# A change to a kernel

A Trainium2 kernel in Tile. Each change is traced through the code before it is run; then its result is given, and at the end why.

## The inputs

From the reference program:

~~~python
D_MODEL = 1024
BATCH = 1
SEQ = 1024
DEPTH = 1
DEC_BATCH = 8
DEC_SEQ = 8
PAST_LEN = 512
PAGE_SIZE = 128
N_BRANCH = 4
MIX_W = D_MODEL // 4
SB_HEADS = 4
SB_HD = MIX_W // SB_HEADS
SB_BLOCK = 128
SB_BIAS_INIT = -7.0
CONV_W = 3
RW_HD = 64
RW_HEADS = MIX_W // RW_HD
RW_DECAY_LORA = 32
RW_A_LORA = 32
RW_G_LORA = 64
RW_COLS = 3 * MIX_W + RW_DECAY_LORA + RW_A_LORA + RW_G_LORA
RW_GN_EPS = 64e-5
CHUNK = 128
SGU_GROUPS = 4
SGU_GD = MIX_W // SGU_GROUPS
N_MEM = 256
X_HEADS = 4
X_HD = D_MODEL // X_HEADS
D_FF = 4 * D_MODEL
ALPHA = (2 * DEPTH) ** 0.25
BETA = (8 * DEPTH) ** -0.25
LN_EPS = 1e-5
OFF_B = 3 * MIX_W
OFF_C = 6 * MIX_W
OFF_D = OFF_C + RW_COLS
IN_COLS = OFF_D + 2 * MIX_W
kernel_name = 'stickbreak_conv_rwkv7_sgu_hybrid_step'
~~~

The reference program's inputs, by name, type and shape:

~~~text
x_prompt: float32 [1, 1024, 1024]
x_sample: float32 [8, 8, 1024]
mem_prompt: float32 [1, 256, 1024]
cache_k: float32 [1, 40, 128, 4, 64]
cache_v: float32 [1, 40, 128, 4, 64]
page_table: int32 [8, 4]
cache_mem_k: float32 [1, 8, 256, 4, 256]
cache_mem_v: float32 [1, 8, 256, 4, 256]
state_conv: float32 [1, 8, 2, 256]
state_wkv: float32 [1, 8, 4, 64, 64]
state_shift: float32 [1, 8, 896]
w_in: float32 [1, 1024, 2944]
sb_bias: float32 [1, 4]
w_gate: float32 [1, 1024, 4096]
b_gate: float32 [1, 4096]
w_branch: float32 [1, 4, 256, 1024]
w_o: float32 [1, 1024, 1024]
conv_w: float32 [1, 3, 256]
rw_mu: float32 [1, 896]
rw_w0: float32 [1, 256]
rw_w2: float32 [1, 32, 256]
rw_a0: float32 [1, 256]
rw_a2: float32 [1, 32, 256]
rw_g2: float32 [1, 64, 256]
rw_kk: float32 [1, 256]
rw_ka: float32 [1, 256]
rw_rk: float32 [1, 4, 64]
rw_gn_g: float32 [1, 256]
rw_gn_b: float32 [1, 256]
sgu_ln_g: float32 [1, 256]
sgu_ln_b: float32 [1, 256]
sgu_ws: float32 [1, 4, 128, 128]
sgu_b: float32 [1, 4, 128]
w_mq: float32 [1, 1024, 1024]
w_mk: float32 [1, 1024, 1024]
w_mv: float32 [1, 1024, 1024]
w_mo: float32 [1, 1024, 1024]
w_up: float32 [1, 1024, 4096]
w_down: float32 [1, 4096, 1024]
ln1_g: float32 [1, 1024]
ln1_b: float32 [1, 1024]
ln2_g: float32 [1, 1024]
ln2_b: float32 [1, 1024]
ln3_g: float32 [1, 1024]
ln3_b: float32 [1, 1024]
~~~

## The kernel

This version passes the check below. Parts that the changes do not touch are left out, as marked.

~~~python
from contextlib import ExitStack
import numpy as np
import concourse.bass as bass
import concourse.tile as tile
from concourse import mybir
F32 = mybir.dt.float32
F32R = mybir.dt.float32r
I32 = mybir.dt.int32
AF = mybir.ActivationFunctionType
ALU = mybir.AluOpType
AX = mybir.AxisListType
PSUM = bass.MemoryType.PSUM
DRAM = bass.MemoryType.DRAM
T = 1088
NP = 1024
CH = ((0, 384), (384, 384), (768, 320))
DEC = float(np.exp(-0.5))
ALPHA = float(2.0 ** 0.25)
C_BG, C_CONV, C_MU, C_W0, C_A0, C_KK, C_KA, C_RK, C_GNG, C_GNB, C_SB = 0, 32, 38, 45, 47, 49, 51, 53, 55, 57, 59
NVEC = 63
CTEMPS = 7
ABUFS = 4
EARLY, LATE = (1, 3), (2, 0)
HR = (slice(0, 64), slice(64, 128))
# ... lines 25 to 30 stand in the diff
        self.ctx, self.tc, self.nc, self.I, self.O, self.dbg = ctx, tc, tc.nc, I, O, dbg
        self.wk2 = False
    def pool(self, name, bufs=1, **kw):
        if kw.get("space") is not DRAM:
            kw["reuse_waits"] = "tile"
        return self.tc.tile_pool(name=name, bufs=bufs, **kw)
    def g(self, name, shape=None, pool=None, dtype=F32):
        return (pool or self.gp).tile(shape or [128, 1152], dtype, name=name, tag="g")
    def mm_ps(self, name="mm"):
        self.mmi += 1
        return self.mmp[self.mmi % len(self.mmp)].tile([128, 512], F32, name=name, tag="mm")
    def wk_ps(self, name="wk", tag="wk"):
        return self.psw.tile([128, 512], F32, name=name, tag=tag, bufs=2 if tag == "wk" and self.wk2 else None)
    def act_tables(self, *after):
        ld = self.nc.scalar.preload_act_table_set("natural_log_exp_and_others")
        for a in after:
            self.tc.add_manual_dep(ld.ins, a.ins.name, mybir.DependencyInfo(mybir.DependencyClass.NoSync, mybir.DependencyReason.DATA),
                                   reason="the functions before it are in another set")
    def split_w(self, src, eng=None, pool=None):
        nc = self.nc
        if pool:
            ph, pl = pool
        else:
            self.wi += 1
            ph, pl = self.wp[self.wi % len(self.wp)]
        raw = self.wraw.tile([128, 1024], F32, name="wraw", tag="raw")
        nc.sync.dma_start(raw, src)
        hi = ph.tile([128, 1024], F32R, name="whi", tag="hi")
        lo = pl.tile([128, 1024], F32R, name="wlo", tag="lo")
        nc.scalar.copy(hi, raw)
        (eng or self.lo_eng).tensor_sub(lo, raw, hi.bitcast(F32))
        return hi, lo
    def gemm_b(self, ps, n, w, x, kts=8, first=True, last=True):
        nc = self.nc
        steps = []
        for kt in range(kts):
            (wh, wl), (xh, xl) = w(kt), x(kt)
            steps += [(wh, xh), (wh, xl), (wl, xh)]
        for i, (a, b) in enumerate(steps):
            nc.tensor.matmul(ps[:, :n], a, b, start=first and i == 0, stop=last and i == len(steps) - 1)
    def gemm_a(self, ps, n, t, act, w, kts=8):
        nc = self.nc
        steps = []
        for kt in range(kts):
            ah, al = act(kt, t)
            wh, wl = w(kt)
            steps += [(ah, wh), (ah, wl)] if t == 8 else [(ah, wh), (al, wh), (ah, wl)]
        for i, (a, b) in enumerate(steps):
            nc.tensor.matmul(ps[:, :n], a, b, start=i == 0, stop=i == len(steps) - 1)
    @staticmethod
    def chunk_act(hi, lo):
        def f(kt, t):
            c, o = (2, 256) if t == 8 else (t // 3, (t % 3) * 128)
            return hi[c][:, kt, o:o + 128], (None if t == 8 else lo[c][:, kt, o:o + 128])
        return f
    def split_act(self, ps, hi, lo, c, kt, off, n):
        nc = self.nc
        nc.scalar.copy(hi[c][:, kt, off:off + n], ps)
        nc.vector.tensor_sub(lo[c][:, kt, off:off + n], ps, hi[c][:, kt, off:off + n].bitcast(F32))
        e = off + n
        if c == 2 and e == 320:
            nc.vector.tensor_copy(hi[2][:, kt, 320:384], lo[2][:, kt, 256:320].bitcast(F32))
    def run(self):
        tc, nc, I, O = self.tc, self.nc, self.I, self.O
# ... lines 95 to 103 left out
        vec = self.vec = const.tile([128, NVEC], F32, name="vec")
        eps = self.eps = const.tile([128, 4], F32, name="eps")
        self.ap = ctx.enter_context(self.pool("act", side="right"))
        self.xhi, self.xlo = self.new_act()
        self.xact = self.chunk_act(self.xhi, self.xlo)
        nc.sync.dma_start(vec, I["vec"])
        nc.sync.dma_start(ident, I["ident"])
        nc.vector.memset(eps[:, 0:1], 1e-5)
        nc.vector.memset(eps[:, 1:2], 64e-5)
        nc.vector.memset(eps[:, 2:3], 1.0)
        self.hC = self.dr.tile([128, 7, 1097], F32, name="hC")
        self.hD = self.dr.tile([128, 9, 512], F32, name="hD")
        self.qk = self.dr.tile([4, 128, T], F32, name="qk")
        self.vA = self.dr.tile([2, 128, 1152], F32, name="vA")
        self.br = [self.dr.tile([2, 128, T], F32, name=f"br{i}") for i in range(4)]
        self.early = {i: self.dr.tile([8, 128, T], F32, name=f"gate{i}") for i in EARLY}
        self.mkv = self.dr.tile([2, 128, 2048], F32, name="mkv")
        self.bonus = self.dr.tile([128, 2, T], F32, name="bonus")
# ... lines 122 to 145 left out
        self.fill(None)
# ... lines 147 to 150 left out
        self.xp = s_m.enter_context(self.pool("mixs", 8))
        self.pw = s_m.enter_context(self.pool("pw"))
        self.sp = s_m.enter_context(self.pool("prod"))
        self.mp = s_m.enter_context(self.pool("brp", 8))
# ... lines 155 to 160 left out
        self.rest(act, w)
    def fill(self, step):
        for _ in range(UNITS[step] if step else 1000):
            if next(self.units, None) is None:
                break
    def fillers(self):
        groups = self.groups()
        load, run = next(groups)
        w = load()
        while run:
            units = run(w)
            yield next(units)
            load, run_next = next(groups, (None, None))
            w = load and load()
            for u in units:
                yield u
            run = run_next
        next(groups, None)
    def groups(self):
        yield from self.h_d()
# ... lines 181 to 192 stand in the diff
                    if m:
                        yield m
            yield None, None
    def load_x(self, c):
        nc, I = self.nc, self.I
        n = CH[c][1]
        for k in range(8):
            rv = self.ct("xraw").rearrange("p r n -> p (r n)")[:, :n]
            nc.sync.dma_start(rv, I[f"x{c}"][:, k, :])
            nc.scalar.copy(self.xhi[c][:, k, :n], rv)
            nc.vector.tensor_sub(self.xlo[c][:, k, :n], rv, self.xhi[c][:, k, :n].bitcast(F32))
        if c == 2:
            nc.vector.tensor_copy(self.xhi[2][:, :, 320:384], self.xlo[2][:, :, 256:320].bitcast(F32))
    def h_tile(self, src, chunks=(0, 1, 2), w=None):
        hi, lo = w or self.split_w(src)
        for c in chunks:
            c0, n = CH[c]
            ps = self.mm_ps()
            self.gemm_b(ps, n, lambda kt: (hi[:, kt * 128:kt * 128 + 128], lo[:, kt * 128:kt * 128 + 128]),
                        lambda kt: (self.xhi[c][:, kt, :n], self.xlo[c][:, kt, :n]))
            yield c, c0, n, ps
    def h_a(self):
        nc, I, O = self.nc, self.I, self.O
        def tile(m):
            def run(w):
                st = self.g("stA", pool=self.db)
                for c, c0, n, ps in self.h_tile(None, w=w):
                    nc.scalar.copy(st[:, c0:c0 + n], ps[:, :n])
                    if c < 2:
                        yield 1
                nc.gpsimd.dma_start(self.qk[m], st[:, :T])
                if m >= 2:
                    nc.gpsimd.dma_start(O["kT"][m - 2], st[:, :T])
                yield 1
            return lambda: self.split_w(I["w_in"][7 + m]), run
        def values(w):
            wv = lambda kt: tuple(a[:, (kt % 4) * 256:(kt % 4) * 256 + 256] for a in w[kt // 4])
            st = [self.g("stv", [128, 9, 128], self.db) for _ in range(2)]
            for t in range(9):
                ps = self.mm_ps()
                self.gemm_a(ps, 256, t, self.xact, wv)
                for pr in range(2):
                    p = ps[:, pr * 128:pr * 128 + 128]
                    if t < 8:
                        nc.scalar.copy(st[pr][:, t, :], p)
                    else:
                        nc.vector.memset(st[pr][64:128, 8, :], 0.0)
                        nc.scalar.copy(st[pr][0:64, 8, :], p[64:128])
# ... lines 241 to 249 left out
        yield lambda: [self.split_w(I["w_v"][j]) for j in range(2)], values
    def sb_chunk(self, ps, w, bias, carry, mask):
        nc = self.nc
        z, e = (self.ab.tile([128, 512], F32, name=x, tag=x) for x in ("z", "e"))
        nc.scalar.activation(z[:, :w], ps, AF.Identity, scale=0.125, bias=bias)
# ... lines 255 to 258 left out
        nc.scalar.activation(e[:, :w], e[:, :w], AF.Exp)
        nc.scalar.activation(e[:, :w], e[:, :w], AF.Ln, bias=self.eps[:, 2:3])
# ... lines 261 to 264 left out
        nc.vector.tensor_tensor_scan(rev, rev, rev, carry if carry is not None else 0.0, op0=ALU.add, op1=ALU.max)
        nc.vector.tensor_sub(z[:, :w], z[:, :w], e[:, :w])
        nc.scalar.activation(z[:, :w], z[:, :w], AF.Exp)
        return z, e
    def branch_a(self, ca):
        nc, I = self.nc, self.I
# ... lines 271 to 276 left out
        nc.vector.tensor_scalar(ptf[:, 0:32], ptf[:, 0:32], 128.0, am[:, 512:513], op0=ALU.mult, op1=ALU.add)
        nc.vector.tensor_scalar(ptf[:, 32:40], ptf[:, 32:40], 32.0, am[:, 513:514], op0=ALU.mult, op1=ALU.add)
# ... lines 279 to 281 left out
        for pr in range(2):
            qs = ca.tile([128, 64], F32, name="qs", tag="qs", bufs=2)
            nc.sync.dma_start(qs, self.qk[pr][:, NP:T])
# ... lines 285 to 290 left out
            nc.sync.dma_start(kv[:, 0:64], self.qk[2 + pr][:, NP:T])
# ... lines 292 to 295 left out
            own.append((qb, kv, qc.rearrange("p s r -> p (s r)")))
        bias = ca.tile([128, 1], F32, name="sbb")
        nc.vector.tensor_mul(bias, self.vec[:, C_SB:C_SB + 1], am[:, 514:515])
        for h in range(1, 4):
            nc.vector.scalar_tensor_tensor(bias, self.vec[:, C_SB + h:C_SB + h + 1], am[:, 514 + h:515 + h], bias, op0=ALU.mult, op1=ALU.add)
        wP = ca.tile([128, 4, 8, 2, 16], F32, name="wP")
        nc.gpsimd.memset(wP, 0.0)
        K, V, Q = {}, {}, {}
        def raw(src, n):
            t = self.ab.tile([128, 512], F32, name="zr", tag="z")[:, :2 * n].rearrange("p (h n) -> p h n", n=n)
            for r in HR:
                nc.sync.dma_start(t[r], src.rearrange("(h e) n -> e h n", h=2))
            return t
        def keys(pr, ob):
            for q in range(2):
                c0 = 512 * ob + 256 * q
                t = raw(self.qk[2 + pr][:, c0:c0 + 256], 256)
                if q == 0:
                    K[pr, ob] = [self.gp.tile([128, 512], F32R, name="k2", tag="k2", bufs=6) for _ in range(2)]
                h = self.ab.tile([128, 2, 256], F32R, name="kh", tag="wT", bufs=3)
                nc.scalar.copy(h, t)
                for hh in range(2):
                    k = K[pr, ob][hh][:, 256 * q:256 * q + 256]
                    nc.scalar.copy(k[0:64], t[0:64, hh])
# ... lines 320 to 322 left out
        def queries(pr, i):
            t = raw(self.qk[pr][:, 128 * i:128 * i + 128], 128)
            hi, lo = Q[pr, i] = [self.gp.tile([128, 2, 128], F32R, name=f"q{x}", tag=f"q{x}", bufs=2) for x in "hl"]
            nc.scalar.copy(hi, t)
            nc.vector.tensor_sub(lo, t, hi.bitcast(F32))
        keys(0, 0)
        queries(0, 0)
        for pr in range(2):
            smp = self.sample_a(pr, own, bias, am, rows, wP)
            alone = False
            for i in range(8):
                if i < 7 or pr == 0:
                    queries(*((pr, i + 1) if i < 7 else (1, 0)))
                if i == 2:
                    keys(pr, 1)
                if i == 6 and pr == 0:
                    keys(1, 0)
                if i % 4 == 0:
                    yT = self.ab.tile([128, 512], F32, name="yT", tag="yT", bufs=1)
                n = (i + 1) * 128
                yps = self.wk_ps("yps", "y")
                carry = [None, None]
                for ob in range(i // 4, -1, -1):
                    o = 512 * ob
                    w = min(512, n - o)
                    zps = [self.psw.tile([128, 512], F32, name="z", tag="z", bufs=1) for _ in range(2)]
                    for hh in range(2):
                        for x in range(2):
                            nc.tensor.matmul(zps[hh][:, :w], Q[pr, i][x][:, hh, :], K[pr, ob][hh][:, :w], start=x == 0, stop=x == 1)
                    for hh in range(2):
                        wt, S = self.sb_chunk(zps[hh][:, :w], w, self.vec[:, C_SB + 2 * pr + hh:C_SB + 2 * pr + hh + 1], carry[hh],
# ... lines 354 to 359 stand in the diff
                        ps = self.transpose_sb([wt[:, j * 128:j * 128 + 128] for j in range(w // 128)])
                        nc.scalar.copy(wT[:, :w // 128, :], ps[:, :w].rearrange("p (j q) -> p j q", q=128))
                        self.fill("wt")
                        for j in range(w // 128):
                            nc.tensor.matmul(yps[HR[hh], 0:128], V[pr, ob][:, j, HR[hh]], wT[:, j, :], start=first and j == 0, stop=ob == 0 and j == w // 128 - 1)
                nc.vector.tensor_copy(yT[:, i % 4 * 128:i % 4 * 128 + 128], yps[:, 0:128])
                if i % 4 == 3:
                    nc.gpsimd.dma_start(self.br[0][pr, :, i * 128 - 384:i * 128 + 128], yT)
            for _ in smp:
                self.fill("z")
    def transpose_sb(self, blocks):
        ps = self.psw.tile([128, 512], F32, name="wtp", tag="wtp", bufs=1)
        for j, b in enumerate(blocks):
            self.nc.tensor.transpose(ps[:b.shape[-1], j * 128:j * 128 + 128], b, self.ident)
        return ps
    def gather(self, t, src, rows, j):
        self.nc.gpsimd.indirect_dma_start(t, None, src, bass.IndirectOffsetOnAxis(ap=rows[:, j:j + 1], axis=0))
    def sample_a(self, s4, own, bias, am, rows, wP):
        nc, I = self.nc, self.I
        zp = self.psw.tile([128, 512], F32, name="zp", tag="d", bufs=1)
# ... lines 380 to 386 left out
        for p in range(2):
            for j in range(4):
# ... lines 389 to 391 left out
                ahead.append((p, j, kp))
# ... lines 393 to 399 left out
        for pr in range(2):
            nc.tensor.matmul(zo[64 * pr:64 * pr + 64, 0:64], own[pr][2][:, 64 * s4:64 * s4 + 64], own[pr][1][:, 0:64], start=True, stop=True)
        m0 = 256 + 128 * s4
        wo, S = self.sb_chunk(zo[:, 0:64], 64, bias, None, (0, 64, am[:, m0:m0 + 64], am[:, m0 + 64:m0 + 128]))
        wp, _ = self.sb_chunk(zp, 512, bias, S[:, 0:1], None)
        yield False
        ps = self.transpose_sb([wp[:, u::4] for u in range(4)])
        src = ps.rearrange("p (a s r) -> p a s r", s=2, r=16)
        dst = wP.rearrange("p u a s r -> p (u a) s r").rearrange("p (c t) s r -> p c (t s) r", t=2)
        for par in range(2):
            nc.vector.tensor_copy(dst[:, :, 3 * par, :], src[:, :, par, :])
# ... lines 411 to 413 left out
        for pr in range(2):
# ... lines 415 to 426 left out
        ps = self.transpose_sb([ys])
        yo = self.ab.tile([128, 64], F32, name="yos", tag="yos", bufs=2)
        for hh in range(2):
            nc.vector.tensor_copy(sv(yo[HR[hh]], 8), ps[HR[hh], 0:128].rearrange("p (s h q) -> p s h q", h=2, q=8)[:, :, hh, :])
        nc.gpsimd.dma_start(self.br[0][:, :, NP + 32 * s4:NP + 32 * s4 + 32].rearrange("r p n -> p r n"), yo.rearrange("p (r n) -> p r n", r=2))
    def branch_b(self):
        nc, I, O, db = self.nc, self.I, self.O, self.db
        load = lambda j: lambda: self.split_w(I["w_in"][11 + j])
        for pr in range(2):
            col = lambda j, pr=pr: self.vec[:, C_CONV + 2 * j + pr:C_CONV + 2 * j + pr + 1]
            x = {}
            def c_part(w, x=x):
                gc = x["gc"] = self.g("gc", pool=db)
                for c, c0, n, ps in self.h_tile(None, w=w):
                    nc.scalar.copy(gc[:, c0:c0 + n], ps[:, :n])
                    yield 1
            def h_part(w, x=x, pr=pr, col=col):
# ... lines 444 to 449 left out
                for c, c0, n, ps in self.h_tile(None, w=w):
                    m = min(n, NP - c0)
                    nc.vector.tensor_mul(zp[:, 2 + c0:2 + c0 + m], gc[:, c0:c0 + m], ps[:, :m])
                    if m < n:
                        nc.vector.tensor_mul(smp[:, :, 2:10], gc[:, NP:T].rearrange("p (s x) -> p s x", x=8),
# ... lines 455 to 462 left out
                nc.vector.tensor_scalar(y[:, :1104], zp[:, 0:1104], col(0), None, op0=ALU.mult)
                for j in (1, 2):
                    nc.vector.scalar_tensor_tensor(y[:, :1104], zp[:, j:j + 1104], col(j), y[:, :1104], op0=ALU.mult, op1=ALU.add)
                yield 1
            def b_part(w, x=x, pr=pr):
                gc, y = x["gc"], x["y"]
                for c, c0, n, ps in self.h_tile(None, w=w):
                    m = min(n, NP - c0)
                    nc.vector.tensor_mul(gc[:, c0:c0 + m], y[:, c0:c0 + m], ps[:, :m])
                    if m < n:
                        nc.vector.tensor_mul(gc[:, NP:T].rearrange("p (s x) -> p s x", x=8),
# ... lines 474 to 477 left out
                nc.gpsimd.dma_start(self.br[1][pr], gc[:, :T])
# ... lines 479 to 482 left out
    def h_d(self):
        nc, I = self.nc, self.I
        for half in range(2):
            def run(w, half=half):
                wd = lambda kt: tuple(a[:, (kt % 4) * 256:(kt % 4) * 256 + 256] for a in w[kt // 4])
                for t0 in (0, 4, 8):
                    st = self.g("stD", [128, 4, 256], self.db)
                    nt = min(4, 9 - t0)
                    P = 128 if t0 < 8 else 64
                    for t in range(t0, t0 + nt):
                        ps = self.mm_ps()
                        self.gemm_a(ps, 256, t, self.xact, wd)
                        d = st[:, t - t0, :]
                        if t < 8:
                            nc.scalar.copy(d, ps[:, :256])
                        else:
                            nc.scalar.copy(d[0:64], ps[64:128, :256])
                            nc.vector.tensor_add(d[0:64], d[0:64], ps[0:64, :256])
                        if t < t0 + nt - 1:
                            yield 1
                    nc.gpsimd.dma_start(self.hD[:P, t0:t0 + nt, half * 256:half * 256 + 256], st[:P, :nt])
                    yield 1
            yield lambda half=half: [self.split_w(I["w_d"][half * 2 + j]) for j in range(2)], run
    def branch_d(self, dp):
        nc, I, O = self.nc, self.I, self.O
# ... lines 508 to 519 left out
        for t0, nt in ((0, 4), (4, 4), (8, 1)):
# ... lines 521 to 523 left out
            for hf, d in enumerate((u, v)):
                nc.sync.dma_start(d[:P, :nt], self.hD[:P, t0:t0 + nt, hf * 256:hf * 256 + 256])
                last.append(nc.scalar.activation(d[:P, :nt], d[:P, :nt], AF.Gelu_apprx_tanh))
# ... lines 527 to 533 left out
            nc.vector.tensor_scalar(rs[:P, :nt, 0:1], mv[:P, :nt, 1:2], 1e-5, None, op0=ALU.add)
            self.rsqrt(rs[:P, :nt, 0:1], rs[:P, :nt, 1:2], rs[:P, :nt, 2:3])
            for t in range(nt):
                nc.vector.tensor_scalar(v[:P, t, :], v[:P, t, :], mv[:P, t, 0:1], rs[:P, t, 2:3], op0=ALU.subtract, op1=ALU.mult)
            for i, f in enumerate((nc.vector.tensor_mul, nc.vector.tensor_add)):
# ... lines 539 to 541 left out
            self.fill("d0")
            for g in range(4):
                e = slice(64 * g, 64 * g + 64)
# ... lines 545 to 547 left out
                nc.vector.scalar_tensor_tensor(u[:P, :nt, e], pv, sb[:P, b0 + g:b0 + g + 1], u[:P, :nt, e], op0=ALU.add, op1=ALU.mult)
            self.fill("d1")
            for pr in range(2):
# ... lines 551 to 555 left out
                nc.scalar.copy(yT[:, :n], ps[:, :n])
                nc.gpsimd.dma_start(self.br[3][pr, :, t0 * 128:t0 * 128 + n], yT[:, :n])
    def layer_norm(self, d, P, n, g, b):
        nc = self.nc
        ng = (n + 511) // 512
        st = self.sm.tile([128, 2, 6], F32, name="bn", tag="bn")
# ... lines 562 to 567 left out
        nc.vector.tensor_scalar(rs[:P, 0:1], mv[:P, 1:2], 1e-5, None, op0=ALU.add)
        self.rsqrt(rs[:P, 0:1], rs[:P, 1:2], rs[:P, 2:3])
        nc.vector.tensor_scalar(d, d, mv[:P, 0:1], rs[:P, 2:3], op0=ALU.subtract, op1=ALU.mult)
# ... lines 571 to 576 left out
    def h_c(self, cc):
        nc, I, O = self.nc, self.I, self.O
# ... lines 579 to 581 left out
        st, w = {}, {}
# ... lines 583 to 586 left out
        def part(m, chunks):
            smp = sv(st[m][:, 1025:1097], 9)
            for c, c0, n, ps in self.h_tile(None, chunks, w[m]):
                k = min(n, NP - c0)
                nc.scalar.copy(st[m][:, 1 + c0:1 + c0 + k], ps[:, :k])
                if k < n:
                    nc.scalar.copy(smp[:, :, 1:9], sv(ps[:, k:n], 8))
# ... lines 594 to 613 left out
    def branch_c(self, cc):
        nc, I, O = self.nc, self.I, self.O
        vec = self.vec
# ... lines 617 to 634 left out
        nxt = self.c_pre(order[1])
        self.fill("first")
        for i, c in enumerate(order):
# ... lines 638 to 648 left out
            d, nxt = nxt, after
        for hh in range(2):
            nc.gpsimd.dma_start(O["p_wkv"][HR[hh]], self.S[0][HR[hh], :, hh, :])
    def c_pre(self, c):
        nc, vec, cc = self.nc, self.vec, self.cc
# ... lines 654 to 660 left out
        def shifted(m, k, name, tag="t"):
            raw, xs = self.ct("raw"), self.cf(name, n, tag)
# ... lines 663 to 681 left out
        sg, a = self.cf("sg", n), self.cf("aa", n)
        for rows, dst, b in ((slice(0, 32), sg, C_W0), (slice(32, 64), a, C_A0)):
            ps = self.wk_ps("lo")
# ... lines 685 to 691 left out
        for pr in range(2):
# ... lines 693 to 710 left out
        nc.scalar.activation(Pp, Pp, AF.Exp, scale=-DEC)
        Pi = sg
        kk, rn = self.cf("kkv", n), self.cf("rn", n)
        for pr in range(2):
            nc.scalar.mul(kk[:, pr], k[:, pr], V(C_KK, pr))
        nc.scalar.activation(rn, kk, AF.Square)
        ps = headsum(rn)
        nc.vector.tensor_scalar(rn, ps, 1e-24, None, op0=ALU.max)
        self.rsqrt(rn, self.cf("rs", n), kk)
        at, bh, kh, v = (self.cf(q, n, "v") for q in ("at", "bh", "kh", "v"))
# ... lines 721 to 724 left out
        for pr in range(2):
# ... lines 726 to 730 left out
        for pr in range(2):
            nc.vector.scalar_tensor_tensor(r[:, pr], r[:, pr], V(C_RK, pr), k[:, pr], op0=ALU.mult, op1=ALU.mult)
        raw = self.ct("raw")
# ... lines 734 to 742 left out
        ps = headsum(r)
        nc.vector.tensor_mul(r, ps, v)
        c0 = NP if smp else 256 * c
# ... lines 746 to 752 left out
        nc.scalar.activation(r, r, AF.Exp, scale=-0.5)
# ... lines 754 to 758 left out
    def c_blocks(self, d):
# ... lines 760 to 762 left out
        at, bh, kh, rt, v = (d[q] for q in ("at", "bh", "kh", "rt", "v"))
# ... lines 764 to 771 left out
        self.fill("blk")
        for pr in range(2):
            for b in range(nblk):
                pb, cs = 2 * pr + b, slice(128 * b, 128 * b + nb)
                ps = self.wk_ps("tk")
                for i, s in enumerate((at, bh, kh, v)):
                    nc.tensor.transpose(ps[:nb, i * 128:i * 128 + 128], s[:, pr, cs], self.ident)
                nc.scalar.copy(tok[:nb, pb].rearrange("p k f -> p (k f)"), ps[:nb, 128:512])
                nc.scalar.copy(X[:nb, pb, :, 1, :], ps[:nb, 0:128].rearrange("p (h i) -> p h i", h=2))
                lm = cc.tile([128, 2, 2, 128], F32, name="lm", tag="lm", bufs=2)
                for hh in range(2):
                    g = self.psw.tile([128, 4, 128], F32, name="gr", tag="gr", bufs=2)
                    for j, (p, q) in enumerate(((bh, at), (bh, rt), (kh, at), (kh, rt))):
                        nc.tensor.matmul(g[:nb, j, :nb], p[HR[hh], pr, cs], q[HR[hh], pr, cs], start=True, stop=True)
                    nc.vector.tensor_mul(LM[:nb, pb, hh, :, :nb], g[:nb, 0:2, :nb], lte)
                    nc.vector.tensor_mul(lm[:nb, hh, :, :nb], g[:nb, 2:4, :nb], lte)
                xy = self.wk_ps("xy")
# ... lines 789 to 793 left out
                nc.scalar.copy(X[:nb, pb, :, 0, :], xy[:nb, 0:128].rearrange("p (h i) -> p h i", h=2))
                nc.scalar.copy(Y[:, pr, cs], xy[:, 128:128 + nb])
    def c_solve(self, d):
# ... lines 797 to 810 left out
        for t in range(1, 32):
# ... lines 812 to 814 left out
            nc.vector.tensor_reduce(Ti[:, 0:h, t:t + 1], tv, axis=AX.X, op=ALU.add)
# ... lines 816 to 820 left out
    def c_uw(self, d):
# ... lines 822 to 827 left out
        if not smp:
            p1 = []
            for pr in range(2):
                p1.append(self.wk_ps("u1"))
                for i in range(4):
                    nc.tensor.matmul(p1[pr][:, i * 128:i * 128 + 128], TT[:, 4 * pr + i, :], Xf[:, (4 * pr + i) * 128:(4 * pr + i) * 128 + 128], start=True, stop=True)
            self.fill("u1")
            for pr in range(2):
                e1 = self.ct("e1").rearrange("p r n -> p (r n)")[:, 0:512].rearrange("p (h f) -> p h f", f=128)
                nc.scalar.copy(e1.rearrange("p h f -> p (h f)"), p1[pr])
# ... lines 838 to 842 left out
            self.fill("u2")
        for pr in range(2):
            ps = self.wk_ps("uw")
# ... lines 846 to 851 left out
            nc.scalar.copy(X[:nb, 2 * pr:2 * pr + nblk, :, 0, :], ps[:nb, 0:128 * nblk].rearrange("p (b h i) -> p b h i", h=2, i=64))
            nc.scalar.copy(WT[:, pr, 0:nb * nblk], ps[:, 256:256 + nb * nblk])
        self.fill("uw")
    def c_chain(self, d):
        nc, cc = self.nc, self.cc
        cols = lambda pr: slice(64 * pr, 64 * pr + 64)
        wide = lambda pr: slice(128 * pr, 128 * pr + 128)
# ... lines 859 to 862 left out
        for hh in range(2):
            nc.vector.tensor_mul(S2[HR[hh], :, hh, :], S[HR[hh], :, hh, :], pc[HR[hh], :, 4:5].to_broadcast([64, 2, 64]))
        S, S2 = S2, S
        for kx in range(4):
            b, q, ts = kx // 2, HR[kx % 2], slice(64 * kx, 64 * kx + 64)
            SA = cc.tile([128, 2, 2, 64], F32, name="SA", tag="SA", bufs=2)
            st = self.psa.tile([128, 2, 512], F32, name="st", tag="st")
# ... lines 870 to 880 left out
            self.fill("chain2")
            for pr in range(2):
                nc.tensor.matmul(sn[:, wide(pr)], tok[q, 2 * pr + b, 0], flat(SA[q, pr]), start=False, stop=pr == 1)
            for pr in range(2):
                for hh in range(2):
                    nc.vector.scalar_tensor_tensor(S2[HR[hh], pr, hh, :], sn[HR[hh], 128 * pr + 64 * hh:128 * pr + 64 * hh + 64], pc[HR[hh], pr, kx:kx + 1],
                                                   tmp[HR[hh], pr, :], op0=ALU.mult, op1=ALU.add)
# ... lines 888 to 891 left out
            self.fill("chain")
            S, S2 = S2, S
        self.S = [S, S2]
    def c_sample(self, d):
        nc, I, O, cm, cc = self.nc, self.I, self.O, self.cm, self.cc
        tok, Mrb, X, WT, rt, Y, pc = (d[q] for q in ("tok", "Mrb", "X", "WT", "rt", "Y", "pc"))
        for pr in range(2):
# ... lines 899 to 904 left out
            yps, ym = self.wk_ps("yss"), self.wk_ps("ym")
# ... lines 906 to 908 left out
            for hh in range(2):
# ... lines 910 to 914 left out
                self.fill("smp")
                nc.tensor.matmul(ym[R, 0:64], SA[0:64, R], Mrb[0:64, 2 * pr, hh, 0:64], start=True, stop=True)
                for i, (src, lh) in enumerate(((SA[0:64, R], tok[0:64, 2 * pr, 0, R]), (tok[0:64, 2 * pr, 2, R], tok[0:64, 2 * pr, 1, R]))):
                    ex = self.ct("ex").rearrange("p r n -> p (r n)")[0:64, 0:512]
                    nc.vector.tensor_mul(ex.rearrange("p (s e) -> p s e", e=64), src[:, None, :].to_broadcast([64, 8, 64]),
# ... lines 920 to 926 left out
    def c_norm(self, d):
        nc, vec, cc, n = self.nc, self.vec, self.cc, d["n"]
        V = lambda q, pr: vec[:, q + pr:q + pr + 1]
        c0 = NP if d["c"] == 4 else 256 * d["c"]
# ... lines 931 to 933 left out
        nc.sync.dma_start(bo, self.bonus[:, :, c0:c0 + n])
        ps = self.wk_ps("gn")
        pv = ps[:, :2 * n].rearrange("p (r n) -> p r n", n=n)
        nc.tensor.matmul(pv, self.bones, Y, start=True, stop=True)
        nc.vector.scalar_tensor_tensor(Y, pv, -1.0 / 64, Y, op0=ALU.mult, op1=ALU.add)
        nc.scalar.activation(q, Y, AF.Square)
        self.fill("norm")
        ps = self.wk_ps("gn")
        pv = ps[:, :2 * n].rearrange("p (r n) -> p r n", n=n)
        nc.tensor.matmul(pv, self.bones, q, start=True, stop=True)
        nc.vector.tensor_scalar(q, pv, 1.0 / 64, 64e-5, op0=ALU.mult, op1=ALU.add)
        self.rsqrt(q, q2, Y)
        for pr in range(2):
            nc.scalar.activation(Y[:, pr], Y[:, pr], AF.Identity, scale=V(C_GNG, pr), bias=V(C_GNB, pr))
        nc.vector.tensor_add(Y, Y, bo)
        self.fill("norm")
        ps = self.wk_ps("gt")
        for pr in range(2):
            nc.tensor.matmul(ps[:, pr * n:pr * n + n], self.lw[64:128, 128 * pr:128 * pr + 128], d["tl"][64:128, :n], start=True, stop=True)
        nc.vector.tensor_mul(Y, Y, ps[:, :2 * n].rearrange("p (r n) -> p r n", n=n))
        nc.gpsimd.dma_start(self.br[2][:, :, c0:c0 + n].rearrange("r p n -> p r n"), Y)
    def mem_kv(self, mp):
        nc, I, O = self.nc, self.I, self.O
        mh, ml = [], []
        def memory():
            for j in range(2):
                raw = self.wraw.tile([128, 1024], F32, name="mraw", tag="raw")
                nc.sync.dma_start(raw, I["memT"][j])
                h = mp.tile([128, 4, 256], F32R, name=f"memh{j}")
                l = mp.tile([128, 4, 256], F32R, name=f"meml{j}")
                rv = raw.rearrange("p (k n) -> p k n", n=256)
                nc.scalar.copy(h, rv)
                nc.vector.tensor_sub(l, rv, h.bitcast(F32))
                mh.append(h)
                ml.append(l)
        x = lambda kt: (mh[kt // 4][:, kt % 4, :], ml[kt // 4][:, kt % 4, :])
        def run(m):
            def units(w):
                if m == 0:
                    memory()
                ps = self.mm_ps()
                self.gemm_b(ps, 256, lambda kt: tuple(a[:, kt * 128:kt * 128 + 128] for a in w), x)
                st = mp.tile([128, 256], F32, name="mst", tag="mst", bufs=2)
                nc.scalar.copy(st, ps[:, :256])
                if m < 8:
                    for o in (self.mkv[0][:, m * 256:m * 256 + 256], O["mkT"][:, m, :]):
                        nc.sync.dma_start(o, st)
                    yield 1
                    return
                yield 1
                tp = self.mm_ps("mtr")
                for t in range(2):
                    nc.tensor.transpose(tp[:, t * 128:t * 128 + 128], st[:, t * 128:t * 128 + 128], self.ident)
                st = mp.tile([128, 256], F32, name="mst", tag="mst", bufs=2)
                nc.scalar.copy(st, tp[:, :256])
                sw = st.rearrange("p (t n) -> p t n", t=2)
                c = slice((m - 8) * 128, (m - 8) * 128 + 128)
                for o in (self.mkv[1].rearrange("p (t n) -> p t n", t=2)[:, :, c], O["mv"][:, :, c]):
                    nc.sync.dma_start(o, sw)
                yield 1
            return units
        for m in range(16):
            yield lambda m=m: self.split_w(I["w_mkv"][m]), run(m)
    def load_br(self, pool, i):
        nc = self.nc
        bh, bl = ([self.g(x, [128, T], pool, F32R) for _ in range(2)] for x in ("bhi", "blo"))
        for c, (c0, n) in enumerate(CH):
            raw = self.wraw.tile([128, 1024], F32, name="braw", tag="raw")
            rv = raw[:, :2 * n].rearrange("p (k n) -> p k n", n=n)
            nc.sync.dma_start(rv, self.br[i][:, :, c0:c0 + n].rearrange("k p n -> p k n"))
            for k in range(2):
# ... lines 1005 to 1081 stand in the diff
        last = [add(LATE[1], m) for m in (6, 7)]
        act = None
        for c in range(3):
            for a in last:
                next(a)
            act = act or self.new_act()
            if c == 2:
                self.wp, self.wi = [w3, w3, *self.wp], -1
                w = [self.split_w(I["w_o"][0, j]) for j in range(4)]
            self.split_mix(mix, act, c)
        return act, w
    def new_act(self):
        hi = [self.ap.tile([128, 8, 384], F32R, name=f"ah{c}") for c in range(3)]
        lo = [self.ap.tile([128, 8, 384 if c < 2 else 320], F32R, name=f"al{c}") for c in range(3)]
        return hi, lo
    def split_mix(self, mix, act, c):
        nc = self.nc
        hi, lo = act
        c0, n = CH[c]
        for m in range(8):
            src = mix[m][:, c0:c0 + n]
            nc.scalar.copy(hi[c][:, m, :n], src)
            nc.vector.tensor_sub(lo[c][:, m, :n], src, hi[c][:, m, :n].bitcast(F32))
            if c == 2:
                nc.vector.tensor_copy(hi[2][:, m, 320:384], lo[2][:, m, 256:320].bitcast(F32))
    def out_proj(self, act, wsrc, xsrc, lnw, spill=None, w0=None):
# ... lines 1108 to 1111 left out
        y, new = [], None
        for half in range(2):
            w = w0 if w0 and half == 0 else [self.split_w(wsrc[half, j]) for j in range(4)]
            ws = lambda kt: tuple(a[:, (kt % 2) * 512:(kt % 2) * 512 + 512] for a in w[kt // 2])
            hs = slice(half * 512, half * 512 + 512)
            for t in range(9):
                P = 128 if t < 8 else 64
                if half == 0:
                    yt = self.g("yacc", [128, 1024])
                    nc.sync.dma_start(yt[:P], xsrc(t))
                    y.append(yt)
                ps = self.mm_ps()
                self.gemm_a(ps, 512, t, self.chunk_act(*act), ws)
                nc.vector.scalar_tensor_tensor(y[t][:P, hs], y[t][:P, hs], ALPHA, ps[:P], op0=ALU.mult, op1=ALU.add)
                if t == 8:
                    ex = self.exp.tile([64, 512], F32, name="ex8", tag="ex8", bufs=1)
                    nc.scalar.copy(ex, ps[64:128])
                    nc.vector.tensor_add(y[t][:P, hs], y[t][:P, hs], ex)
                if half == 1:
# ... lines 1131 to 1133 left out
                    if t >= 3:
                        new = new or self.new_act()
                        self.to_act(new, y, t - 3)
        for t in (6, 7, 8):
            self.to_act(new, y, t)
        return y, new
    def norm_rows(self, d, P, g, b):
        nc = self.nc
        st = self.sm.tile([128, 2, 6], F32, name="bn", tag="bn")
# ... lines 1143 to 1147 left out
        nc.scalar.activation(rs[:P, 0:1], mv[:P, 1:2], AF.Sqrt, bias=self.eps[:P, 0:1])
        nc.vector.reciprocal(rs[:P, 0:1], rs[:P, 0:1])
        nc.vector.scalar_tensor_tensor(rs[:P, 1:2], mv[:P, 0:1], -1.0, rs[:P, 0:1], op0=ALU.mult, op1=ALU.mult)
        for i in range(2):
            c = slice(i * 512, i * 512 + 512)
            nc.scalar.activation(d[:, c], d[:, c], AF.Identity, scale=rs[:P, 0:1], bias=rs[:P, 1:2])
            nc.vector.tensor_mul(d[:, c], d[:, c], g[:, c])
            nc.gpsimd.tensor_add(d[:, c], d[:, c], b[:, c])
    def to_act(self, act, y, t):
        nc = self.nc
        hi, lo = act
        P = 128 if t < 8 else 64
        c, o = (2, 256) if t == 8 else (t // 3, (t % 3) * 128)
        for j in range(2):
            ps = self.wk_ps("tr")
# ... lines 1163 to 1166 left out
            ks = slice(4 * j, 4 * j + 4)
            nc.scalar.copy(hi[c][:, ks, o:o + P], pv)
            nc.vector.tensor_sub(lo[c][:, ks, o:o + P], pv, hi[c][:, ks, o:o + P].bitcast(F32))
            if t == 8:
                nc.vector.tensor_copy(hi[2][:, ks, 320:384], lo[2][:, ks, 256:320].bitcast(F32))
    def softmax(self, ps, name="pT"):
# ... lines 1173 to 1176 left out
        nc.vector.tensor_scalar(mx, mx, -0.0625, None, op0=ALU.mult)
        p = sm.tile([128, 2, 256], F32, name="p", tag="p", bufs=2)
        su = sm.tile([128, 2], F32, name="su", tag="su", bufs=2)
        for h in range(2):
            nc.scalar.activation(p[:, h, :], v[:, h, :], AF.Exp, bias=mx[:, h:h + 1], scale=0.0625, accum_out=su[:, h:h + 1])
        nc.vector.reciprocal(su, su)
        for h in range(2):
            nc.vector.tensor_scalar(p[:, h, :], p[:, h, :], su[:, h:h + 1], None, op0=ALU.mult)
        tp = self.wk_ps("ptr")
# ... lines 1186 to 1189 left out
        nc.scalar.copy(pT.rearrange("p a b -> p (a b)"), tp)
        return pT
    def sample_x(self, qs, split):
        nc, I, pm = self.nc, self.I, self.pm
# ... lines 1194 to 1196 left out
        def own(src, name):
# ... lines 1198 to 1200 left out
            for s4 in range(4):
                v, c = src(s4), 8 * s4
                nc.scalar.copy(t4[:, :, :, s4, c:c + 8], v)
# ... lines 1204 to 1206 left out
        for s2, hp in parts:
            qz = own(lambda s4: qs[:, 4 * hp:4 * hp + 4, 32 * s2 + 8 * s4:32 * s2 + 8 * s4 + 8].rearrange("p (a b) q -> p a b q", b=2), "qz")
            ps = self.wk_ps("sps")
            for s4 in range(4):
                w = self.split_w(I["cmk"][4 * s2 + s4, hp])
# ... lines 1212 to 1217 left out
            r, lo = slice(64 * s2 + 32 * hp, 64 * s2 + 32 * hp + 32), pm.tile([128, 512], F32, name="slo", tag="p", bufs=2)
            nc.scalar.copy(lo[r], ps[32:64])
            nc.vector.tensor_add(z[r], lo[r], ps[0:32])
        pT = self.softmax(z, "pTs").rearrange("p (h k) (s a t) -> p k h s a t", k=2, s=2, a=2)
        for s2, hp in parts:
            pz = own(lambda s4: pT[:, :, :, s2, hp, 8 * s4:8 * s4 + 8], "pz")
            ps = self.wk_ps("ops")
            for s4 in range(4):
                w = self.split_w(I["cmv"][4 * s2 + s4, hp])
# ... lines 1227 to 1233 left out
            nc.scalar.copy(o[0:64], ps[0:64])
            tr = self.wk_ps("otr")[:, 0:128].rearrange("p (k t) -> p k t", t=32)
            for k in range(4):
                nc.tensor.matmul(tr[:, k, :], o[0:64, k * 128:k * 128 + 128], sel, start=True, stop=True)
            split(tr, 32, 2, 256 + 32 * s2, slice(4 * hp, 4 * hp + 4))
    def rest(self, act, w):
        nc, I, O, ctx = self.nc, self.I, self.O, self.ctx
# ... lines 1241 to 1244 left out
        rows = lambda d: (lambda t: d[t * 128:min(T, t * 128 + 128)])
# ... lines 1246 to 1251 left out
        q = [self.g("q") for _ in range(8)]
        at = self.new_act()
        qs = pm.tile([128, 8, 64], F32, name="qs")
        for m in range(8):
            hi, lo = self.split_w(I["w_mq"][m])
            for c, (c0, n) in enumerate(CH):
                ps = self.mm_ps()
                self.gemm_b(ps, n, lambda kt: (hi[:, kt * 128:kt * 128 + 128], lo[:, kt * 128:kt * 128 + 128]),
                            lambda kt: (x1[0][c][:, kt, :n], x1[1][c][:, kt, :n]))
                k = min(n, NP - c0)
                nc.scalar.copy(q[m][:, c0:c0 + k], ps[:, :k])
                if k < n:
                    nc.scalar.copy(qs[:, m, :], ps[:, k:n])
        def split(ps, n, c, o, ks):
            nc.scalar.copy(at[0][c][:, ks, o:o + n], ps)
            nc.vector.tensor_sub(at[1][c][:, ks, o:o + n], ps, at[0][c][:, ks, o:o + n].bitcast(F32))
        sample = self.sample_x(qs, split)
        for t in range(8):
            c, o = t // 3, (t % 3) * 128
            for hp in range(2):
                ps = self.mm_ps("sc")
# ... lines 1273 to 1278 left out
                ov = self.wk_ps("ov")
# ... lines 1280 to 1285 left out
                split(ov.rearrange("p (k q) -> p k q", q=128), 128, c, o, slice(4 * hp, 4 * hp + 4))
            for _ in range(4):
                next(sample)
        for _ in sample:
            pass
# ... lines 1291 to 1295 left out
        def up(m, pool):
            h_, l_ = self.g("fh", pool=fp, dtype=F32R), self.g("fl", pool=pool, dtype=F32R)
            hi, lo = self.split_w(I["w_up"][m])
            for c, (c0, n) in enumerate(CH):
                ps = self.mm_ps()
                self.gemm_b(ps, n, lambda kt: (hi[:, kt * 128:kt * 128 + 128], lo[:, kt * 128:kt * 128 + 128]),
                            lambda kt: (x2[0][c][:, kt, :n], x2[1][c][:, kt, :n]))
# ... lines 1303 to 1305 left out
                nc.scalar.copy(h_[:, c0:c0 + n], r[:, :n])
                nc.vector.tensor_sub(l_[:, c0:c0 + n], r[:, :n], h_[:, c0:c0 + n].bitcast(F32))
            nc.vector.tensor_copy(h_[:, T:1152], l_[:, NP:T].bitcast(F32))
            return h_, l_
        def down(ms, hl, last=None):
            w = [self.split_w(I["w_down"][m]) for m in ms]
            act = lambda kt, t: tuple(a[:, t * 128:t * 128 + 128] for a in hl[kt])
            for t in (range(9) if not last else (8, *range(8))):
                P = 128 if t < 8 else 64
                for half in range(2):
                    hs = slice(half * 512, half * 512 + 512)
# ... lines 1317 to 1376 left out
    for c, (c0, n) in enumerate(CH):
# ... lines 1378 to 1386 left out
    d["w_gate"] = _ktiles(a["w_gate"][0], 128).reshape(32, 128, 1024)
# ... lines 1388 to 1427 left out
def _post(o):
# ... lines 1429 to 1434 left out
    pw = o["p_wkv"].reshape(2, 64, 2, 64).transpose(2, 0, 3, 1).reshape(1, 1, 4, 64, 64)
# ... lines 1436 to 1444 left out
    return tuple(np.ascontiguousarray(x) for x in out)
# ... lines 1446 to 1459 left out
~~~

## The check

Each version is built for the chip and then run in the instruction-level simulator with its race detector on. The run must end, and the outputs must be finite and agree with the reference within bounds. A version can fail by a data race, a semaphore race, a deadlock, NaN or inf, wrong values, a read of memory that it has not written, or a refusal by the build. The simulator fills memory that was never written with NaN and refuses most reads of bytes that still belong to an earlier tile. Tile gives a tile its slot at its first write; tiles of one tag take their slots in the order in which the code first writes them, while other ready work may be reordered; a deadlock over slots is found when the kernel is built.

## Change 1, to the kernel above

~~~diff
--- before.py
+++ after.py
@@ -25,6 +25,7 @@
 def sv(a, x):
     return a.rearrange("p (s x) -> p s x", x=x)
 AHEAD = 1
+MORE = ()
 UNITS = dict(first=8, pre=1, blk=1, u1=1, u2=0, uw=0, chain=1, chain2=0, smp=1, norm=1, d0=1, d1=1, z=1, wt=0)
 class Kern:
     def __init__(self, ctx, tc, I, O, dbg=None):
@@ -181,12 +182,9 @@
         yield from self.h_a()
         yield from self.branch_b()
         mem = self.mem_kv(self.memx)
-        yield next(mem)
         self.s_db.close()
         with self.pool("early", 4) as ep:
-            self.pw = ep
             for i in EARLY:
-                yield next(mem)
                 for g in self.gate_early(ep, i):
                     yield g
                     m = next(mem, None)
@@ -354,6 +352,8 @@
                                               (i * 128 - o, 128, am[:, 0:128], am[:, 128:256]) if carry[hh] is None else None)
                         first, carry[hh] = carry[hh] is None, S[:, 0:1]
                         self.fill("z")
+                        if hh and (pr, i) in MORE:
+                            self.fill("z")
                         if not alone or ob == 0 and hh == 1:
                             alone = next(smp, False)
                         wT = self.ab.tile([128, 4, 128], F32, name="wT", tag="wT", bufs=3)
@@ -1005,77 +1005,73 @@
                 nc.scalar.copy(bh[k][:, c0:c0 + n], rv[:, k, :])
                 nc.vector.tensor_sub(bl[k][:, c0:c0 + n], rv[:, k, :], bh[k][:, c0:c0 + n].bitcast(F32))
         return bh, bl
-    def gate_w(self, i, m):
-        nc, I = self.nc, self.I
-        w = self.split_w(I["w_gate"][8 * i + m])
+    def branch_w(self, i, m):
+        nc = self.nc
         raw = self.wraw.tile([128, 1024], F32, name="pwr", tag="raw")[:, :256]
-        nc.sync.dma_start(raw, I["w_br"][i, m])
+        nc.sync.dma_start(raw, self.I["w_br"][i, m])
         ph = self.pw.tile([128, 256], F32R, name="pwh", tag="pwh", bufs=2)
         pl = self.pw.tile([128, 256], F32R, name="pwl", tag="pwl", bufs=2)
         nc.scalar.copy(ph, raw)
         nc.vector.tensor_sub(pl, raw, ph.bitcast(F32))
-        return w, (ph, pl)
-    def gate_tile(self, i, m, br, pp_ps, sgp, early=False, w=None):
-        nc, I = self.nc, self.I
-        bh, bl = br
-        (hi, lo), (ph, pl) = w or self.gate_w(i, m)
-        for c, (c0, n) in enumerate(CH):
-            cs = slice(c0, c0 + n)
-            ps = self.mm_ps()
-            self.gemm_b(ps, n, lambda kt: (hi[:, kt * 128:kt * 128 + 128], lo[:, kt * 128:kt * 128 + 128]),
-                        lambda kt: (self.xhi[c][:, kt, :n], self.xlo[c][:, kt, :n]))
-            pp = pp_ps()
-            self.gemm_b(pp, n, lambda kt: (ph[:, kt * 128:kt * 128 + 128], pl[:, kt * 128:kt * 128 + 128]),
-                        lambda kt: (bh[kt][:, cs], bl[kt][:, cs]), kts=2)
-            sg = sgp.tile([128, 384], F32, name="sg", tag="sg", bufs=2 if early else 3)
-            b = 8 * i + m
-            if early:
-                r, d = sg[:, :n], sgp.tile([128, 384], F32, name="sd", tag="sd", bufs=2)[:, :n]
-                nc.vector.tensor_scalar(d, ps[:, :n], self.vec[:, b:b + 1], -80.0, op0=ALU.add, op1=ALU.max)
-                nc.scalar.activation(d, d, AF.Exp, scale=-1.0)
-                nc.scalar.activation(r, d, AF.Ln, bias=self.eps[:, 2:3])
-                nc.scalar.activation(r, r, AF.Exp, scale=-1.0)
-                nc.vector.scalar_tensor_tensor(d, d, 1.0, r, op0=ALU.add, op1=ALU.mult)
-                nc.vector.scalar_tensor_tensor(r, d, 2.0, r, op0=ALU.subtract, op1=ALU.mult)
-                nc.vector.scalar_tensor_tensor(r, r, -1.0, pp[:, :n], op0=ALU.mult, op1=ALU.mult)
-                yield cs, r
-                continue
-            nc.scalar.activation(sg[:, :n], ps[:, :n], AF.Sigmoid, bias=self.vec[:, b:b + 1])
-            nc.vector.tensor_mul(sg[:, :n], sg[:, :n], pp[:, :n])
-            yield cs, sg[:, :n]
+        return ph, pl
     def gate_early(self, pool, i):
-        br = []
         def run(m):
             def units(w):
-                if m == 0:
-                    br.extend(self.load_br(pool, i))
-                for cs, p in self.gate_tile(i, m, br, lambda: self.mm_ps("pp"), pool, True, w):
-                    self.nc.sync.dma_start(self.early[i][m, :, cs], p)
+                for c, c0, n, ps in self.h_tile(None, w=w):
+                    st = pool.tile([128, 384], F32, name="gst", tag="gst", bufs=3)
+                    self.nc.scalar.copy(st[:, :n], ps[:, :n])
+                    self.nc.sync.dma_start(self.early[i][m, :, c0:c0 + n], st[:, :n])
                     yield 1
             return units
         for m in range(8):
-            yield lambda m=m: self.gate_w(i, m), run(m)
+            yield lambda m=m: self.split_w(self.I["w_gate"][8 * i + m]), run(m)
     def gates(self, w3):
-        nc, I, mp = self.nc, self.I, self.mp
-        w = self.gate_w(LATE[0], 0)
-        br = self.load_br(mp, LATE[0])
-        mix = []
+        nc, I = self.nc, self.I
+        w0 = self.split_w(I["w_gate"][8 * LATE[0]])
+        br, mix = {}, {}
+        for i in (LATE[0], EARLY[0]):
+            br[i] = self.load_br(self.mp, i)
         def add(i, m):
-            if i == LATE[0]:
-                mix.append(self.g("mix", pool=self.xp))
-                nc.sync.dma_start(mix[m][:, :T], self.early[EARLY[0]][m])
-                ad = self.sp.tile([128, T], F32, name="add", tag="add", bufs=2)
-                nc.sync.dma_start(ad, self.early[EARLY[1]][m])
-                nc.gpsimd.tensor_add(mix[m][:, :T], mix[m][:, :T], ad)
-            for cs, p in self.gate_tile(i, m, br, lambda: self.wk_ps("pp"), self.sp, w=None if i != LATE[0] or m else w):
-                nc.gpsimd.tensor_add(mix[m][:, cs], mix[m][:, cs], p)
+            early = i in EARLY
+            if early:
+                gm = self.sp.tile([128, T], F32, name="add", tag="add", bufs=2)
+                nc.sync.dma_start(gm, self.early[i][m])
+            else:
+                w = w0 if i == LATE[0] and m == 0 else self.split_w(I["w_gate"][8 * i + m])
+            p = self.branch_w(i, m)
+            bh, bl = br[i]
+            new = m not in mix
+            if new:
+                mix[m] = self.g("mix", [128, T], self.xp)
+            part = lambda a, kt: tuple(x[:, kt * 128:kt * 128 + 128] for x in a)
+            for c, (c0, n) in enumerate(CH):
+                cs = slice(c0, c0 + n)
+                if early:
+                    src = sg = gm[:, cs]
+                else:
+                    ps = self.mm_ps()
+                    self.gemm_b(ps, n, lambda kt: part(w, kt), lambda kt: (self.xhi[c][:, kt, :n], self.xlo[c][:, kt, :n]))
+                    src, sg = ps[:, :n], self.sp.tile([128, 384], F32, name="sg", tag="sg", bufs=3)[:, :n]
+                pp = self.wk_ps("pp")
+                self.gemm_b(pp, n, lambda kt: part(p, kt), lambda kt: (bh[kt][:, cs], bl[kt][:, cs]), kts=2)
+                nc.scalar.activation(sg, src, AF.Sigmoid, bias=self.vec[:, 8 * i + m:8 * i + m + 1])
+                nc.vector.tensor_mul(mix[m][:, cs] if new else sg, sg, pp[:, :n])
+                if not new:
+                    nc.gpsimd.tensor_add(mix[m][:, cs], mix[m][:, cs], sg)
                 yield
+        def early(i):
+            for m in range(8):
+                yield from add(i, m)
         for m in range(8):
-            if m == 4:
-                nxt = self.load_br(mp, LATE[1])
+            if m % 4 == 0:
+                i = EARLY[m // 4]
+                if m:
+                    br[i] = self.load_br(self.mp, i)
+                more = early(i)
             for _ in add(LATE[0], m):
-                pass
-        br = nxt
+                for _ in range(3):
+                    next(more, None)
+        br[LATE[1]] = self.load_br(self.mp, LATE[1])
         for m in range(6):
             for _ in add(LATE[1], m):
                 pass
~~~

### Trace

1. The hunks, in order.
- Constants: `MORE = ()` is added.
- `groups()`: `yield next(mem)` before `self.s_db.close()` goes, as do `self.pw = ep` and the per-branch `yield next(mem)`. This touches the lifetime of pool `db` and the order of the 16 memory groups.
- `branch_a`: a second `self.fill("z")` runs when `(pr, i) in MORE`.
- `gate_w` becomes `branch_w`, with tags `raw`, `pwh`, `pwl`.
- `gate_early` stores raw projections through `gst` (3 buffers of [128, 384]) into DRAM `self.early[i]`. `gate_tile` is gone.
- `gates`: `br` and `mix` become dictionaries. `add` handles early branches from `gm` (tag `add`). The 24 steps of `early(i)` are interleaved with `add(LATE[0], m)`. Tags `g` in `mp` and `xp`, `sg`, `add`, and PSUM tags `mm` and `wk` are touched.

2. `MORE`. It is the empty tuple, so `(pr, i) in MORE` is false on every trip and no filler is added. Closed.

3. Count of memory groups. `mem_kv` yields 16. Before, 1 + 2 were taken ahead and the remaining 13 inside the loops. Now two branches of 8 gate tiles call `next(mem, None)` 16 times, so all 16 are taken, the last one after the last gate group. `mp` tiles are still filled at `m == 0`. Closed.

4. Moment of `self.s_db.close()`. `fillers` runs `yield next(units)` for a group, then calls `next(groups, (None, None))`, and only then runs the remaining units. If the last group of `branch_b` is `b_part`, its first unit covers chunk 0. The following `next(groups)` leaves `branch_b` and now reaches `self.s_db.close()` directly. The units still to come write `gc[:, c0:c0 + m]` for chunks 1 and 2 and issue `nc.gpsimd.dma_start(self.br[1][pr], gc[:, :T])`, and `gc` comes from `self.g("gc", pool=db)`. Previously the extra `yield next(mem)` put a whole group between the two. The yields of `branch_b` stand in lines 479 to 482, which are left out. How a late access to a tile of a closed pool is treated is not shown either. The exposure is real, since the `gst` tiles of `early` may take those bytes, but its outcome stays open.

5. `gate_early` itself. For c = 0, 1, 2 the scalar copy writes `st[:, :n]` with n = 384, 384, 320, and the sync DMA stores exactly those columns. The three cover 0 to 1087, which is T. Source and destination are both [128, n]. `gates` later reads `self.early[i][m]`, the same [128, T], so every byte has been written. Bias and sigmoid now come later: `activation(sg, src, AF.Sigmoid, bias=self.vec[:, 8 * i + m:...])` uses the same vector column as before. Closed.

6. Slots of `mp` (8 buffers, tag `g`). `load_br` takes 2 `bhi` and 2 `blo`, so branches 2 and 1 fill all 8. At m = 4 branch 3 wants 4 more. Has branch 1 been finished in the code by then? Each `add(2, m)` yields 3 times and each yield runs 3 `next(more)`, which is 9 steps per m. After m = 0, 1, 2 that is 27, more than the 24 steps of `early(1)`. Its four tiles have no later reader and can be freed. `early(3)` gets 36 steps for its 24 in m = 4 to 7, so branch 0 also finds slots. No slot wait on a later instruction appears.

7. Weights and `gm`. `w0` is split first and used at i = 2, m = 0, where `w = w0 if i == LATE[0] and m == 0` selects it. An early `add` takes one `gm` of the two-buffer tag `add`, and `src = sg = gm[:, cs]` makes the sigmoid in place at the same addresses. `pwh` and `pwl` have two slots each: while `early(i)` is interleaved with `add(LATE[0], m)`, at most one late and one early pair are live at a time, since `early` finishes tile m before it starts m + 1. During one late m the early side does allocate three pairs, while the late pair stays live until chunk 2. That pair holds one slot, and the early pairs can use the other if slots come from the free pool, as the allocator is described. No finding is drawn from this.

8. First trip of the interleave, by hand. At m = 0, `i = EARLY[0] = 1` and `more = early(1)`. `add(2, 0)` starts: `new = m not in mix` is True, and `mix[0] = self.g("mix", [128, T], self.xp)` is created. Chunk c = 0 has cs = 0:384. `nc.vector.tensor_mul(mix[m][:, cs] if new else sg, sg, pp[:, :n])` writes `mix[0][:, 0:384]`, and the generator yields.

9. The caller now runs `for _ in range(3): next(more, None)`. The first `next` enters `add(1, 0)`, where `new = m not in mix` is False because key 0 exists. Its chunk 0 does `nc.gpsimd.tensor_add(mix[m][:, cs], mix[m][:, cs], sg)` on columns 0:384, which have been written.

10. The second `next` does chunk 1 of `add(1, 0)` with cs = 384:768. The same `tensor_add` reads `mix[0][:, 384:768]`. Has any instruction written these bytes? The only writer under the new name is chunk 1 of `add(2, 0)`, which is still suspended after chunk 0. The old full-width initialization `nc.sync.dma_start(mix[m][:, :T], self.early[EARLY[0]][m])` is removed. The third `next` repeats this for 768:1088. Both reads come before the first write in code order, so there is no producer on which a dependency could be placed.

11. What follows the bad read. The late generator resumes with its stored `new = True` and runs `tensor_mul` into `mix[0][:, 384:768]`, then into 768:1088. That overwrites the sums, so branch 1's contribution to m = 0 in chunks 1 and 2 would be lost. Even with benign contents in those bytes the values would be wrong.

12. Other trips. After chunk 1 of `add(2, 0)`, `early(1)` starts m = 1: key 1 is absent, `new` is True, and all three chunks are written by `tensor_mul` before `add(2, 1)` begins. After chunk 2 it does m = 2. During late m = 1 it does m = 3, 4 and 5, and during m = 2 it does 6 and 7. Every later `add(2, m)` therefore finds its key complete and adds. For branch 3 at m = 4 all eight keys exist: `mix[0]` is complete and `new` is False. The middle and last trips are sound, so the fault sits in the first tile only.

13. Weighing. The read in step 10 is certain on every schedule: `mix[0]` columns 384 to 1087 are read by GpSimd before anything writes them under that name. They hold never-written bytes or an earlier pool's tile. The overwrite of step 11 would give wrong values, but it comes after that read. The early close of `db` in step 4 comes earlier in the run and could surface as a race or a build refusal, but it rests on omitted lines and on builder behaviour not shown. The forecast is a read of unwritten or foreign memory in `gates`.

Verdict before the run: it reads memory that it has not written, or goes out of bounds (chance of passing: 3 in 100).

### Result

The version read memory that it had not written, or went out of bounds.

~~~text
RuntimeError: Attempt to read data for sbuf tensor mix_8854 (id: 868) accessed memory that's potentially conflicting with
  - cmask_858 (line 618, 
~~~

## Trying a fix

Step 10 found it: `mix_8854` (id 868) is likely `mix[0]`, read by `tensor_add` at columns 384 onward. The bytes conflict with `cmask_858`, to which line 618 belongs; the message is cut there. The choice `new` must be made per chunk, which also cures step 11's overwrite.

~~~diff
--- before.py
+++ after.py
@@ -1029,5 +1029,5 @@
         nc, I = self.nc, self.I
         w0 = self.split_w(I["w_gate"][8 * LATE[0]])
-        br, mix = {}, {}
+        br, mix, done = {}, {}, set()
         for i in (LATE[0], EARLY[0]):
             br[i] = self.load_br(self.mp, i)
@@ -1041,10 +1041,11 @@
             p = self.branch_w(i, m)
             bh, bl = br[i]
-            new = m not in mix
-            if new:
+            if m not in mix:
                 mix[m] = self.g("mix", [128, T], self.xp)
             part = lambda a, kt: tuple(x[:, kt * 128:kt * 128 + 128] for x in a)
             for c, (c0, n) in enumerate(CH):
                 cs = slice(c0, c0 + n)
+                new = (m, c) not in done
+                done.add((m, c))
                 if early:
                     src = sg = gm[:, cs]
~~~

Whichever generator reaches a chunk of `mix[m]` first now writes it, and the other adds. For tile 0, branch 2 writes chunk 0 and branch 1 writes chunks 1 and 2. No tile, slot or byte is added. The left risk is what the first fault may have hidden: the early close of `db` and the two-slot tags `pwh` and `pwl`. The build accepted both, which makes a pass likely. Chance of passing: 77 in 100.

The patched version passed the check.

The run confirms the per-chunk choice: the read error is gone, and the values agree with the reference in the simulator; the patched version was not run on a chip. The patch cures the fault. It gives up nothing: the interleave of `early(i)` with `add(LATE[0], m)` stays whole, and no order is added. No printed line shows another place to mend. The early close of `db` passed along with it, but no run tested that hunk alone.

## Why change 1 failed

The deciding rule comes from the code and the check: every byte of an accumulator must be written before its first read, either by a fill of the whole tile before the first add or by each piece's own first write. Before the change, the full-width load of `early[EARLY[0]]` filled `mix[m]` before any add. A chip would be harmed: the resumed `add(2, 0)`, with `new` still True, drops branch 1's contribution to two chunks whatever the stale bytes held.

The trace in hindsight. Steps 8 to 10 decided it, with step 11 for the lost contribution; these hold, as do the recounts of step 6. The result settles the kind of bytes left open in step 13: another tile's. Step 4 rested on left-out lines; the patched version keeps that early close and passed, so the check raised nothing there. Step 7 leaned on the allocator for `pwh` and `pwl`; that allocation also stands in the patched version.

To carry over. When generators that accumulate into one tile are interleaved in pieces, check that each piece is written, by a fill of the whole tile or by its own first write, before anything adds to it, and that no later write replaces the sum. Run the pieces in the real order of the yields, beginning with the first tile.
